# A change to a kernel

A Trainium2 kernel in Tile. Each change is traced through the code before it is run; then its result is given, and at the end why.

## The inputs

From the reference program:

~~~python
D_MODEL = 1024
BATCH = 1
SEQ = 512
DEPTH = 1
CHUNK = 64
D_MIX = D_MODEL
D_LRU = D_MIX // 2
D_SGU = D_MIX - D_LRU
LRU_HEADS = 8
LRU_HEAD_DIM = D_LRU // LRU_HEADS
CONV_WIDTH = 4
LRU_C = 8.0
SGU_HEADS = 8
SGU_HEAD_DIM = D_SGU // SGU_HEADS
SGU_BLOCK = 128
N_GROUPS = 4
EXPERTS_PER_GROUP = 8
N_EXPERTS = N_GROUPS * EXPERTS_PER_GROUP
TOP_K = 2
D_EXPERT = D_MODEL // 2
MOE_BLOCK = 512
EPS = 1e-6
kernel_name = "hybrid_rglru_gmlp_hmoe_block"
_drawn_inputs = setup_inputs
def setup_inputs(seed: int = 0) -> dict:
    key = jax.random.key(seed)
    ks = jax.random.split(key, 32)
    f32 = jnp.float32
    L = DEPTH
    nrm = lambda k, shape, scale: jax.random.normal(k, shape, f32) * scale
    gain = lambda k, shape: 1.0 + 0.01 * jax.random.normal(k, shape, f32)
    base = jax.random.uniform(ks[10], (L, D_LRU), f32, 0.9, 0.999) ** (1.0 / LRU_C)
    lru_lambda = jnp.log(base) - jnp.log1p(-base)
    return {
        "x": nrm(ks[0], (BATCH, SEQ, D_MODEL), 1.0),
        "c": nrm(ks[1], (BATCH, D_MODEL), 1.0),
        "ada_w": nrm(ks[2], (L, D_MODEL, 6 * D_MODEL), D_MODEL ** -0.5),
        "ada_b": nrm(ks[3], (L, 6 * D_MODEL), 0.01),
        "norm1_g": gain(ks[4], (L, D_MODEL)),
        "w_in": nrm(ks[5], (L, D_MODEL, 2 * D_MIX), D_MODEL ** -0.5),
        "conv_w": nrm(ks[6], (L, CONV_WIDTH, D_LRU), CONV_WIDTH ** -0.5),
        "conv_b": nrm(ks[7], (L, D_LRU), 0.01),
        "gate_a_w": nrm(ks[8], (L, LRU_HEADS, LRU_HEAD_DIM, LRU_HEAD_DIM), LRU_HEAD_DIM ** -0.5),
        "gate_a_b": nrm(ks[9], (L, D_LRU), 0.01),
        "gate_i_w": nrm(ks[11], (L, LRU_HEADS, LRU_HEAD_DIM, LRU_HEAD_DIM), LRU_HEAD_DIM ** -0.5),
        "gate_i_b": nrm(ks[12], (L, D_LRU), 0.01),
        "lru_lambda": lru_lambda,
        "sgu_ln_g": gain(ks[13], (L, D_SGU)),
        "sgu_ln_b": nrm(ks[14], (L, D_SGU), 0.01),
        "sgu_w": nrm(ks[15], (L, SGU_HEADS, SGU_BLOCK, SGU_BLOCK), SGU_BLOCK ** -0.5),
        "sgu_b": gain(ks[16], (L, SGU_HEADS, SGU_BLOCK)),
        "w_out": nrm(ks[17], (L, D_MIX, D_MODEL), D_MIX ** -0.5),
        "norm2_g": gain(ks[18], (L, D_MODEL)),
        "router_group_w": nrm(ks[19], (L, D_MODEL, N_GROUPS), D_MODEL ** -0.5),
        "router_group_b": nrm(ks[20], (L, N_GROUPS), 0.01),
        "router_expert_w": nrm(ks[21], (L, D_MODEL, N_EXPERTS), D_MODEL ** -0.5),
        "router_expert_b": nrm(ks[22], (L, N_EXPERTS), 0.01),
        "expert_w1": nrm(ks[23], (L, N_EXPERTS, D_MODEL, D_EXPERT), D_MODEL ** -0.5),
        "expert_w3": nrm(ks[24], (L, N_EXPERTS, D_MODEL, D_EXPERT), D_MODEL ** -0.5),
        "expert_w2": nrm(ks[25], (L, N_EXPERTS, D_EXPERT, D_MODEL), D_EXPERT ** -0.5),
        "final_g": gain(ks[26], (D_MODEL,)),
    }
def setup_inputs(seed=0):
    import zlib
    import numpy as np
    out = dict(_drawn_inputs(seed))
    spreads = {}
    factors = {'norm1_g': 12.86,
     'conv_b': 28.624,
     'gate_a_b': 64.0,
     'gate_i_b': 195.792,
     'sgu_ln_g': 200.0,
     'sgu_ln_b': 200.0,
     'sgu_b': 64.0,
     'norm2_g': 35.219,
     'router_group_b': 29.417,
     'router_expert_b': 118.173,
     'final_g': 164.374}
    for name, (base, spread) in spreads.items():
        noise = np.random.default_rng([zlib.crc32(name.encode()), seed]).standard_normal(out[name].shape)
        drawn = base * np.exp(spread * noise) if base else spread * noise
        out[name] = __import__('jax').numpy.asarray(drawn.astype(out[name].dtype))
    for name, factor in factors.items():
        out[name] = (out[name] * factor).astype(out[name].dtype)
    return out
~~~

## The kernel

This version passes the check below. Parts that the changes do not touch are left out, as marked.

~~~python
import numpy as np
import concourse.bass as bass
import concourse.tile as tile
from concourse import mybir
from concourse._compat import with_exitstack
from contextlib import ExitStack
F32 = mybir.dt.float32
F32R = mybir.dt.float32r
BF = mybir.dt.bfloat16
I32 = mybir.dt.int32
AF = mybir.ActivationFunctionType
OP = mybir.AluOpType
AX = mybir.AxisListType
P = 128
S, D, KD = 512, 1024, 8
NT = S // P
E, F, FC = 32, 512, 4
SLOT = 64
NP = E // 2
OVER_AT = 7
FB, FA = 4, 3
NOVER = S * 2 // (SLOT + 1)
WP, WQ = 5, 2
WARM = 18
EPS = 1e-6
@with_exitstack
def trunk(ctx, tc, a, out):
    nc = tc.nc
    sync, act, pool, dve, pe = nc.sync, nc.scalar, nc.gpsimd, nc.vector, nc.tensor
    ctx.enter_context(tc.manual_schedule(engines={mybir.EngineType.SP}))
    const = ctx.enter_context(tc.tile_pool(name="const", bufs=1))
    wp = ctx.enter_context(tc.tile_pool(name="wp", bufs=WP))
    small = ctx.enter_context(tc.tile_pool(name="small", bufs=2))
    psum = ctx.enter_context(tc.tile_pool(name="psum", bufs=2, space=bass.MemoryType.PSUM))
    ft = ctx.enter_context(tc.tile_pool(name="ft", bufs=2))
    front = ctx.enter_context(ExitStack())
    fp = front.enter_context(tc.tile_pool(name="fp", bufs=1))
    mixer = ctx.enter_context(ExitStack())
    fa = mixer.enter_context(tc.tile_pool(name="fa", bufs=1, side="right"))
    ring = ["h", "y", "c"]
    turn = [0]
    def bank(tag=None, shape=(P, 512), dt=F32):
        if tag is None:
            tag = ring[turn[0] % 3]
            turn[0] += 1
        return psum.tile(list(shape), dt, name=tag)
    def wtile(shape):
        return wp.tile(list(shape), F32, name="w8")
    def w8r():
        return ft.tile([P, 2, 2, 512], F32R, name="w8r", bufs=4)
    def t4(shape):
        return ft.tile(list(shape), F32, name="w8r", bufs=4)
    def t2(shape):
        return ft.tile(list(shape), F32, name="t2", bufs=6)
    def l8(dt=F32):
        return const.tile([P, 4, S], dt, name="l8", bufs=5)
    def split(hi, lo, src):
        act.activation(hi, src, AF.Copy)
        dve.tensor_tensor(lo, src, hi.bitcast(F32), op=OP.subtract)
    def three(o, w, x, first, last):
        pe.matmul(o, w[0], x[0], start=first, stop=False)
        pe.matmul(o, w[1], x[0], start=False, stop=False)
        pe.matmul(o, w[0], x[1], start=False, stop=last)
    def rep(v, n):
        return v.rearrange("p (a o) -> p a o", o=1).to_broadcast([P, v.shape[1], n])
    off = {}
    rows = []
    def load_rows(q, tile_, items):
        n = 0
        for name, ap in items:
            ap = ap.rearrange("(k p) -> k p", p=P)
            k = ap.shape[0]
            q.dma_start(tile_[n:n + k], ap)
            off[name] = n
            n += k
        return n
    by_hand = ctx.enter_context(ExitStack())
    by_hand.enter_context(tc.manual_schedule())
    rows_a = fa.tile([P, P], F32, name="rows_a")
    rows_b = fa.tile([P, P], F32, name="rows_b")
    pool.memset(rows_a, 0.0)
    pool.memset(rows_b, 0.0)
    rows_c = fa.tile([KD, P], F32, name="rows_c")
    x2 = const.tile([P, NT, D], F32, name="x2")
# ... lines 85 to 89 left out
    jp = fa.tile([P, P], F32, name="jp")
    pool.iota(jp, pattern=[[1, P]], base=0, channel_multiplier=-1, allow_small_or_imprecise_dtypes=True)
    ident = const.tile([P, P], F32, name="ident")
    dve.tensor_scalar(ident, jp, 0.0, None, op0=OP.is_equal)
    identr = const.tile([P, P], F32R, name="identr")
    dve.tensor_copy(identr, ident)
    before = fp.tile([P, P], BF, name="before")
    dve.tensor_scalar(before, jp, 0.0, None, op0=OP.is_gt)
    ones = fp.tile([P, P], BF, name="ones")
    dve.memset(ones, 1.0)
    onesf = fa.tile([P, 64], F32, name="onesf")
    dve.memset(onesf, 1.0)
    pidx = fa.tile([P, P], F32, name="pidx")
    pool.iota(pidx, pattern=[[0, P]], base=0, channel_multiplier=1, allow_small_or_imprecise_dtypes=True)
    slot = const.tile([P, P], F32, name="slot")
    pool.iota(slot, pattern=[[1, P]], base=1, channel_multiplier=0, allow_small_or_imprecise_dtypes=True)
    eidx = fp.tile([P, 1, E], F32, name="eidx")
    pool.iota(eidx, pattern=[[0, 1], [1, E]], base=0, channel_multiplier=0, allow_small_or_imprecise_dtypes=True)
    gidx = fp.tile([P, 4, 8], F32, name="gidx")
    pool.iota(gidx, pattern=[[1, 4], [0, 8]], base=0, channel_multiplier=0, allow_small_or_imprecise_dtypes=True)
    half = const.tile([P, 4], F32, name="half")
    for c in range(4):
        dve.tensor_scalar(half[:, c:c + 1], pidx[:, :1], 64.0, None, op0=OP.is_ge if c % 2 else OP.is_lt)
    onesq = fp.tile([P, P], F32, name="onesq")
    dve.memset(onesq, 1.0)
    quad = fa.tile([P, P], F32, name="quad")
# ... lines 116 to 118 left out
    eps = const.tile([P, 1], F32, name="eps")
# ... lines 120 to 123 left out
    class Ada:
        def __init__(self, pieces):
            self.pieces, self.sum = pieces, quad
        def load(self):
            n = len(self.pieces)
            step = (self.pieces[1] - self.pieces[0]) if n > 1 else 0
            w = a["ada_w"][0]
            self.w = []
            for kk in range(2):
                t = wtile((P, 4, 512))
                for q in range(n):
                    f = 512 // n
                    sync.dma_start(t[:, :, q * f:(q + 1) * f],
                                   w.rearrange("(k p) f -> p k f", p=P)[:, 4 * kk:4 * kk + 4,
                                                                       self.pieces[q]:self.pieces[q] + f])
                self.w.append(t)
        def mm(self, kk=None):
            if kk != 1:
                self.ps = bank("m")
            for k in range(KD) if kk is None else range(4 * kk, 4 * kk + 4):
                j = k % 4
                pe.matmul(self.ps[32 * j:32 * j + 32], crep[:, k, :], self.w[k // 4][:, j, :],
                          start=(k < 4), stop=(k >= 4), tile_position=(0, 32 * j))
            if kk != 0:
                self.m = t2((P, 512))
                act.activation(self.m, self.ps, AF.Copy)
        def add(self, eng):
            self.m, self.sum = t2((P, 512)), onesq
            if eng is dve:
                for k in range(KD):
                    w = self.w[k // 4][:, k % 4, :]
                    if k == 0:
                        dve.tensor_scalar(self.m, w, cond[:, 0:1], None, op0=OP.mult)
                    else:
                        dve.scalar_tensor_tensor(self.m, w, cond[:, k:k + 1], self.m, op0=OP.mult, op1=OP.add)
            else:
                for k in range(KD):
                    w = self.w[k // 4][:, k % 4, :]
                    act.activation(w, w, AF.Copy, scale=cond[:, k:k + 1])
                a, b = self.w
                pool.tensor_tensor(a, a, b, op=OP.add)
                pool.tensor_tensor(a[:, 0:2], a[:, 0:2], a[:, 2:4], op=OP.add)
                pool.tensor_tensor(self.m, a[:, 0], a[:, 1], op=OP.add)
        def columns(self):
            ps = bank("m", (P, 4))
            for q in range(4):
                pe.matmul(ps[:, q:q + 1], self.m[:, q * P:(q + 1) * P], self.sum[:, 0:1], start=True, stop=True)
            return ps
        def row(self, t):
            ps = bank("m")
            pe.matmul(ps, self.sum, self.m, start=True, stop=True)
            dve.tensor_tensor(t, ps, t, op=OP.add)
    class Block:
        def __init__(self, src):
            self.src, self.raw, self.r = src, [], []
        def load(self, kk):
            raw = wtile((P, 4, 512))
            sync.dma_start(raw, self.src[:, 4 * kk:4 * kk + 4, :])
            self.raw.append(raw)
        def split(self, k):
            raw = self.raw[k // 4][:, k % 4]
            if k % 2 == 0:
                self.parts = w8r()
            hi, lo = self.parts[:, k % 2, 0], self.parts[:, k % 2, 1]
            act.activation(hi, raw, AF.Copy)
            self.r.append((hi, lo))
            return lambda: dve.tensor_tensor(lo, raw, hi.bitcast(F32), op=OP.subtract)
    unit = [Ada((256 * q, 1024 + 256 * q)) for q in range(4)]
    unit += [Ada((2048,)), Ada((2560,))]
# ... lines 193 to 204 left out
    def spread(t, ap):
        sync.dma_start(t, bass.AP(tensor=ap.tensor, offset=ap.offset, ap=[[0, P], [1, t.shape[1]]]))
    sbb = fa.tile([P, 4, P], F32, name="sbb")
    src = a["sgu_b"][0].rearrange("(c h) i -> h c i", h=2)
    for h in range(2):
        s = src[h]
        sync.dma_start(sbb[64 * h:64 * h + 64],
                       bass.AP(tensor=s.tensor, offset=s.offset, ap=[[0, 64]] + [list(q) for q in s.ap]))
    for kk in range(2):
        b_v.load(kk)
    unit[4].load()
    gw = []
    for name in ("gate_a_w", "gate_i_w"):
        t = fa.tile([P, 4, P], F32, name=name)
        pool.memset(t, 0.0)
        src = a[name][0].rearrange("(c h) d e -> h d c e", h=2)
        for h in range(2):
            sync.dma_start(t[64 * h:64 * h + 64, :, 64 * h:64 * h + 64], src[h])
        gw.append(t)
    g1b = fp.tile([P, D], F32, name="g1b")
    spread(g1b, a["ada_b"][0, 2048:3072])
# ... lines 226 to 233 left out
    wr = fp.tile([P, KD, 40], F32, name="wr")
# ... lines 235 to 237 left out
    rb = fp.tile([P, 40], F32, name="rb")
# ... lines 239 to 241 left out
    g2b = const.tile([P, D], F32, name="g2b")
# ... lines 243 to 250 left out
    def rstd_of(ms):
        n = ms.shape[1]
        v = small.tile([P, n], F32, name=f"rs_v{n}")
        r = small.tile([P, n], F32, name=f"rs_r{n}")
        t = small.tile([P, n], F32, name=f"rs_t{n}")
# ... lines 256 to 261 left out
        dve.tensor_tensor(r, r, t, op=OP.mult)
        return r
    cond = fp.tile([P, KD], F32, name="cond")
    act.activation(cond, ident[:, 0:KD], AF.Silu)
    pt = bank("m", (P, KD))
    pe.transpose(pt, rows_c, ident[0:KD, 0:KD])
    act.activation(cond, pt, AF.Silu)
    crep = fa.tile([P, KD, 32], F32, name="crep")
    dve.tensor_copy(crep, rep(cond, 32))
    warm = fa.tile([P, 1], F32, name="warm")
    act.activation(warm, ident[:, 0:1], AF.Sqrt)
    def keep_warm(n):
        pt = bank("m", (P, P))
        for i in range(n):
            pe.matmul(pt, ident, ident, start=True, stop=True)
    keep_warm(WARM)
    cols_a = const.tile([P, P], F32, name="cols_a")
    cols_b = fa.tile([P, P], F32, name="cols_b")
    def ca(name, k, n=1):
        return cols_a[:, off[name] + k:off[name] + k + n]
    def cb_(name, k):
        return cols_b[:, off[name] + k:off[name] + k + 1]
    ss = fp.tile([P, NT], F32, name="ss")
    hl = const.tile([P, KD, S], F32R, name="b16l")
    hh = const.tile([P, KD, S], F32R, name="b16h")
# ... lines 287 to 289 left out
    def norm1(t):
        if t == 0:
            dve.scalar_tensor_tensor(xns[t], x2[:, t, :], 1.0 / D, x2[:, t, :], op0=OP.mult, op1=OP.mult,
                                     accum_out=ss[:, t:t + 1])
        else:
            act.activation(xns[t], x2[:, t, :], AF.Square, scale=1.0 / 32.0, accum_out=ss[:, t:t + 1])
        dve.tensor_scalar(xns[t], x2[:, t, :], rstd_of(ss[:, t:t + 1]), None, op0=OP.mult)
    def turn1(t):
        for kk in range(2):
            pt = bank(shape=(P, 4, P))
            for q in range(4):
                pe.transpose(pt[:, q, :], xns[t][:, (4 * kk + q) * P:(4 * kk + q + 1) * P], ident)
            turns.append(pt)
    def turned1(t):
        act.activation(hT[0][:, :, t * P:(t + 1) * P], turns[2 * t], AF.Copy)
        dve.tensor_copy(hT[1][:, :, t * P:(t + 1) * P], turns[2 * t + 1])
    s1 = const.tile([P, 2, KD], F32, name="s1")
    s2c = const.tile([P, 2, KD], F32, name="s2c")
    def modulate(u, q, s, gain, bias):
        ps = u.columns()
        t = small.tile([P, 2], F32, name="modt")
        dve.scalar_tensor_tensor(t, ps[:, 2:4], 1.0, ca("ada", bias + 8 + 2 * q, 2), op0=OP.add, op1=OP.add)
        dve.tensor_tensor(s[:, 1, 2 * q:2 * q + 2], ps[:, 0:2], ca("ada", bias + 2 * q, 2), op=OP.add)
        dve.tensor_tensor(s[:, 0, 2 * q:2 * q + 2], t, ca(gain, 2 * q, 2), op=OP.mult)
    def normed(k):
        hs = [(j, hT[j // 4][:, j % 4, :], s1[:, 0, j:j + 1], s1[:, 1, j:j + 1]) for j in (k, k + 1)]
        for j, h, g, b in hs:
            act.activation(hh[:, j, :], h, AF.Identity, scale=g, bias=b)
        for j, h, g, b in hs:
            dve.tensor_scalar(h, h, g, b, op0=OP.mult, op1=OP.add)
            dve.tensor_tensor(hl[:, j, :], h, hh[:, j, :].bitcast(F32), op=OP.subtract)
# ... lines 321 to 323 left out
    def high_to(n):
        while done[0] < min(n, len(flat)):
            b, k = flat[done[0]]
            rest.append(b.split(k))
            done[0] += 1
    def low():
        while rest:
            rest.pop(0)()
    def split_to(n):
        while done[0] < min(n, len(flat)):
            high_to(done[0] + 1)
            low()
    def proj_step(b, k, ps, cs=range(4)):
        w, x = b.r[k], (hh[:, k, :], hl[:, k, :])
        for n, (i, j) in enumerate(((0, 0), (1, 0), (0, 1))):
            for c in cs:
                sl = slice(c * P, (c + 1) * P)
                lhs, rhs = (x[j][:, sl], w[i]) if b is b_v else (w[i][:, sl], x[j])
                pe.matmul(ps[c], lhs, rhs, start=(k == 0 and n == 0), stop=(k == KD - 1 and n == 2))
    def banks4():
        return [bank() for c in range(4)]
    norm1(0)
    turn1(0)
# ... lines 347 to 349 left out
    pt = bank("m", (P, P))
    pe.transpose(pt, rows_a, ident)
    dve.tensor_copy(cols_a, pt)
    turned1(0)
# ... lines 354 to 367 left out
    ps = banks4()
# ... lines 369 to 383 left out
    pt = bank("m", (P, P))
    pe.transpose(pt, rows_b, ident)
    dve.tensor_copy(cols_b, pt)
    sw = [t2((P, 4, P)) for i in range(2)]
    for i in range(2):
        act.dma_start(sw[i], a["sgu_w"][0].rearrange("h i j -> i h j")[:, 4 * i:4 * i + 4, :])
# ... lines 390 to 396 left out
    split_to(12)
    by_hand.close()
    xr = l8()
    for c in range(4):
        act.activation(xr[:, c, :], ps[c], AF.Copy)
    wT = fa.tile([P, 8, P], F32, name="wT")
    for hp in range(2):
        pt = bank("m", (P, 4, P))
        for q in range(4):
            pe.transpose(pt[:, q, :], sw[hp][:, q, :], ident)
        dve.tensor_copy(wT[:, 4 * hp:4 * hp + 4, :], pt)
    dve.memset(wT[64:P, :, 0:64], 0.0)
    lam = cols_b[:, off["lam"]:off["lam"] + 4]
    sp = fa.tile([P, 10, 4], F32, name="sp")
# ... lines 411 to 427 left out
    hb = fa.tile([P, 8], F32, name="hb")
    dve.tensor_scalar(hb, cols_b[:, off["gab"]:off["gab"] + 8], 0.5, None, op0=OP.mult)
    xc = l8()
    def conv(c):
        dve.tensor_scalar(xc[:, c, :], xr[:, c, :], cb_("cw", 12 + c), cb_("cb", c), op0=OP.mult, op1=OP.add)
        for s in range(1, 4):
            dve.scalar_tensor_tensor(xc[:, c, s:], xr[:, c, :S - s], cb_("cw", 4 * (3 - s) + c), xc[:, c, s:],
                                     op0=OP.mult, op1=OP.add)
# ... lines 436 to 461 left out
    for c in range(4):
        for i, t in enumerate((ra, ia)):
            ps = bank("m")
            pe.matmul(ps, gw[i][:, c, :], xc[:, c, :], start=True, stop=True)
            act.activation(t[:, c, :], ps, AF.Sigmoid, bias=cb_('gab' if i==0 else 'gib', c))
    mv = fa.tile([P, NT, 2], F32, name="mv")
    for t in range(NT):
        st = small.tile([P, 6], F32, name="bst")
# ... lines 470 to 476 left out
    def lru_a(c):
        q, al, xi = t2s[c], ra[:, c, :], ia[:, c, :]
        dve.scalar_tensor_tensor(q, al, 1.0, q, op0=OP.add, op1=OP.mult)
        pool.tensor_scalar(al, q, -1.0, 1.0, op0=OP.mult, op1=OP.add)
        dve.tensor_tensor(xi, xi, xc[:, c, :], op=OP.mult)
        dve.scalar_tensor_tensor(q, al, 1.0, q, op0=OP.add, op1=OP.mult)
        act.activation(q, q, AF.Sqrt)
    def lru_b(c):
        q, al, xi = t2s[c], ra[:, c, :], ia[:, c, :]
        dve.tensor_tensor(xi, xi, q, op=OP.mult)
        dve.tensor_tensor_scan(xi, al, xi, 0.0, op0=OP.mult, op1=OP.add)
    ps = banks4()
# ... lines 489 to 506 left out
    for c in range(4):
        g = t2((P, S))
        act.activation(g, ps[c], AF.Gelu_apprx_tanh)
        gs.append(g)
    for c in range(4):
        lru_b(c)
# ... lines 513 to 517 left out
    ps = banks4()
# ... lines 519 to 529 left out
    split_to(36)
    yy.append([l8(F32R), l8(F32R)])
    for c in range(4):
        g = t2((P, S))
        act.activation(g, ps[c], AF.Gelu_apprx_tanh)
        sT = bank("m", (P, NT, P))
        for t in range(NT):
            for h in range(2):
                hd = 2 * c + h
                pe.matmul(sT[64 * h:64 * h + 64, t, :], vn[:, t, hd * 64:hd * 64 + 64], wT[:, hd, :],
                          start=True, stop=True, tile_position=(0, 64 * h))
        sv = t2((P, NT, P))
        dve.scalar_tensor_tensor(sv, sT, cb_("lng", c),
                                 sbb[:, c, :].rearrange("p (o i) -> p o i", o=1).to_broadcast([P, NT, P]),
                                 op0=OP.mult, op1=OP.add)
        dve.tensor_tensor(g, g, sv.rearrange("p t i -> p (t i)"), op=OP.mult)
        split(yy[1][0][:, c, :], yy[1][1][:, c, :], g)
    mixer.close()
    wq = ctx.enter_context(tc.tile_pool(name="wq", bufs=WQ, side="right"))
    nh = const.tile([P, NT, D], F32R, name="b16h")
    nl = const.tile([P, NT, D], F32R, name="b16l")
    def out_step(hf, t, k, ps):
        y, sl = yy[k // 4], slice(t * P, (t + 1) * P)
        three(ps, (y[0][:, k % 4, sl], y[1][:, k % 4, sl]), b_o[hf].r[k], k == 0, k == KD - 1)
    def out_add(hf, t, ps):
        cs = slice(hf * 512, (hf + 1) * 512)
        mx = t2((P, 512))
        dve.tensor_tensor(mx, ps, g1b[:, cs], op=OP.mult)
        dve.tensor_tensor(x2[:, t, cs], x2[:, t, cs], mx, op=OP.add)
    ss2 = fp.tile([P, NT, 2], F32, name="ss2")
    xTs = [[None, None] for t in range(NT)]
    def turned(hf, t):
        cs = slice(hf * 512, (hf + 1) * 512)
        pt = bank("m", (P, 4, P))
        for q in range(4):
            k = 4 * hf + q
            pe.transpose(pt[:, q, :], x2[:, t, k * P:(k + 1) * P], ident)
        xTs[t][hf] = t2((P, 4, P))
        act.activation(nl[:, t, cs], x2[:, t, cs], AF.Square, scale=1.0 / 32.0, accum_out=ss2[:, t, hf:hf + 1])
        act.activation(xTs[t][hf], pt, AF.Copy)
    ps = banks4()
    for k in range(KD):
# ... lines 572 to 587 left out
    a2, sh2 = s2c[:, 0], s2c[:, 1]
    brep = [t2((P, 4, P)) for kk in range(2)]
    for kk in range(2):
        dve.tensor_copy(brep[kk], rep(sh2[:, 4 * kk:4 * kk + 4], P))
    def logit_bias():
        ps = bank("m", (P, 40))
        for k in range(KD):
            pe.matmul(ps, brep[k // 4][:, k % 4, :], wr[:, k, :], start=(k == 0), stop=(k == KD - 1))
        dve.tensor_tensor(rb, ps, rb, op=OP.add)
        for k in range(KD):
            pool.tensor_scalar(wr[:, k, :], wr[:, k, :], a2[:, k:k + 1], None, op0=OP.mult)
    lg = fp.tile([P, NT, 40], F32, name="lg")
    rs2 = [None] * NT
    chosen = fp.tile([P, NT, E], BF, name="chosen")
    ohs = fp.tile([P, NT, 2, E], F32, name="ohs")
    gtop = fp.tile([P, NT, 8], F32, name="gtop")
    etop = fp.tile([P, NT, 8], F32, name="etop")
    rank = const.tile([P, NT, E], F32, name="rank")
    g4b = const.tile([P, 2, NT, 4 * SLOT], F32R, name="l8", bufs=5)
    lps = [None] * NT
    def logits(t, hf):
        if hf == 0:
            lps[t] = bank("m", (P, 40))
        for k in range(4 * hf, 4 * hf + 4):
            pe.matmul(lps[t], xTs[t][hf][:, k % 4, :], wr[:, k, :], start=(k == 0), stop=(k == KD - 1))
        if hf == 0:
            return
        s2 = small.tile([P, 1], F32, name="s2")
        dve.tensor_tensor(s2, ss2[:, t, 0:1], ss2[:, t, 1:2], op=OP.add)
        r = rstd_of(s2)
        rs2[t] = r
        dve.scalar_tensor_tensor(lg[:, t, :], lps[t], r, rb, op0=OP.mult, op1=OP.add)
        act.activation(nh[:, t, :], x2[:, t, :], AF.Copy, scale=r)
    def route(t):
        gl, el = lg[:, t, 0:8], lg[:, t, 8:40]
        gi = small.tile([P, 8], mybir.dt.uint32, name="gi")
        ei = small.tile([P, 8], mybir.dt.uint32, name="ei")
        other = small.tile([P, 4, 8], F32, name="other")
# ... lines 626 to 634 left out
    def ranks(t):
        ps = bank("m", (P, E))
        for tt in range(t):
            pe.matmul(ps, ones, chosen[:, tt, :], start=(tt == 0), stop=False)
        pe.matmul(ps, before, chosen[:, t, :], start=(t == 0), stop=True)
        dve.scalar_tensor_tensor(rank[:, t, :], ps, 1.0, chosen[:, t, :], op0=OP.add, op1=OP.mult)
        onehot(g4b[:, 0, t:t + 1, :], rank[:, t:t + 1, 0:4], 4, SLOT)
    def parts(t):
        for hf in range(2):
            cs = slice(hf * 512, (hf + 1) * 512)
            dve.scalar_tensor_tensor(nl[:, t, cs], x2[:, t, cs], rs2[t], nh[:, t, cs].bitcast(F32), op0=OP.mult,
                                     op1=OP.subtract)
    def onehot(g, rk, ne, ns):
        n = g.shape[1]
        dve.tensor_tensor(g.rearrange("p t (e i) -> p t e i", e=ne),
                          slot[:, :ns].rearrange("p (a b i) -> p a b i", a=1, b=1).to_broadcast([P, n, ne, ns]),
                          rk.rearrange("p t (e o) -> p t e o", o=1).to_broadcast([P, n, ne, ns]), op=OP.is_equal)
        return g
    g4s = [g4b[:, q % 2] for q in range(E // 4)]
    def gather0(t, i=None):
        if i is None:
            gather0(t, 0)
            gather0(t, 1)
        else:
            src = (nh, nl)[i]
            for k in range(KD):
                pe.matmul(acc[k // 2][:, k % 2, :], src[:, t, k * P:(k + 1) * P], g4s[0][:, t, :],
                          start=(t == 0 and i == 0 and k % 2 == 0), stop=(t == NT - 1 and i == 1),
                          skip_group_check=True)
    def scale_shift(o, ps, k):
        if k % 2:
            dve.tensor_scalar(o, ps, a2[:, k:k + 1], sh2[:, k:k + 1], op0=OP.mult, op1=OP.add)
        else:
            act.activation(o, ps, AF.Identity, scale=a2[:, k:k + 1], bias=sh2[:, k:k + 1])
    turned(0, 0)
    logit_bias()
    by_hand = ExitStack()
    by_hand.enter_context(tc.manual_schedule())
    for t in range(NT):
        ps = bank("h")
        for k in range(KD):
            out_step(1, t, k, ps)
            if k == 1 and t > 0:
                turned(1, t - 1)
            if k == 2 and t > 1:
                ranks(t - 2)
                parts(t - 2)
            if k == 4 and t > 0:
                logits(t - 1, 0)
                logits(t - 1, 1)
                route(t - 1)
            if k == 7 and t == NT - 1:
                logits(t, 0)
            if k == 6 and t < NT - 1:
                turned(0, t + 1)
        out_add(1, t, ps)
    ranks(NT - 2)
    parts(NT - 2)
    acc = [bank(tag, (P, 2, 4 * SLOT)) for tag in ("c", "c", "y", "y")]
    gather0(0, 0)
    turned(1, NT - 1)
    gather0(0, 1)
    logits(NT - 1, 1)
    gather0(1)
    gather0(2)
    route(NT - 1)
    ranks(NT - 1)
    parts(NT - 1)
    gather0(NT - 1)
    xT4b = [const.tile([P, KD, 4 * SLOT], F32, name="l8", bufs=5) for q in range(2)]
    xT4s = [xT4b[q % 2] for q in range(E // 4)]
    for k in range(KD):
        scale_shift(xT4s[0][:, k, :], acc[k // 2][:, k % 2, :], k)
    unit[11].row(g2b[:, 512:1024])
    by_hand.close()
    gd = fp.tile([P, NT, 4], F32, name="gd")
    gsum = fp.tile([P, NT], F32, name="gsum")
    wt = fp.tile([P, 5, NT], F32, name="wt")
    dve.tensor_tensor(gd, lg[:, :, 0:4], gtop[:, :, 0:1].to_broadcast([P, NT, 4]), op=OP.subtract)
    act.activation(gd, gd, AF.Exp)
    dve.tensor_tensor(wt[:, 0], etop[:, :, 1], etop[:, :, 0], op=OP.subtract)
    act.activation(wt[:, 0], wt[:, 0], AF.Exp)
    dve.tensor_reduce(gsum, gd, axis=AX.X, op=OP.add)
    dve.tensor_scalar(wt[:, 1], wt[:, 0], 1.0, None, op0=OP.add)
    dve.tensor_tensor(wt[:, 1], wt[:, 1], gsum, op=OP.mult)
    dve.reciprocal(wt[:, 3], wt[:, 1])
    dve.tensor_tensor(wt[:, 4], wt[:, 3], wt[:, 0], op=OP.mult)
    for i in range(2):
        dve.tensor_tensor(ohs[:, :, i, :], ohs[:, :, i, :], rep(wt[:, 3 + i], E), op=OP.mult)
    dve.tensor_tensor(ohs[:, :, 0, :], ohs[:, :, 0, :], ohs[:, :, 1, :], op=OP.add)
    wtp = const.tile([P, NT, 2, E], F32R, name="wtp")
    act.activation(wtp[:, :, 0, :], ohs[:, :, 0, :], AF.Copy)
    dve.tensor_tensor(wtp[:, :, 1, :], ohs[:, :, 0, :], wtp[:, :, 0, :].bitcast(F32), op=OP.subtract)
    ps = bank("m", (P, E))
    for tt in range(NT):
        pe.matmul(ps, ones, chosen[:, tt, :], start=(tt == 0), stop=(tt == NT - 1))
    nb = t2((P, 3, E))
    count = nb[:, 2]
    dve.tensor_copy(count, ps)
    dve.tensor_scalar(nb[:, 0], count, SLOT + 0.5, None, op0=OP.is_ge)
    for j in range(1, (S - SLOT + P - 1) // P):
        dve.tensor_scalar(nb[:, 1], count, SLOT + j * P + 0.5, None, op0=OP.is_ge)
        dve.tensor_tensor(nb[:, 0], nb[:, 0], nb[:, 1], op=OP.add)
    dve.memset(nb[:, 1], 1.0)
    upto = const.tile([P, 2, E], F32, name="upto")
    dve.tensor_tensor_scan(upto[:, 1], nb[:, 1], nb[:, 0], 0.0, op0=OP.mult, op1=OP.add)
    dve.tensor_tensor(upto[:, 0], upto[:, 1], nb[:, 0], op=OP.subtract)
    n_over = const.tile([P, 1], I32, name="n_over")
    dve.tensor_copy(n_over, upto[:, 1, E - 1:E])
    over_le = t2((P, NOVER, E))
    dve.tensor_tensor(over_le, upto[:, 1:2, :].to_broadcast([P, NOVER, E]),
                      rep(slot[:, 0:NOVER], E), op=OP.is_lt)
    over_e = fp.tile([P, NOVER], F32, name="over_e")
    dve.tensor_reduce(over_e, over_le, axis=AX.X, op=OP.add)
    over_id = const.tile([P, NOVER], I32, name="over_id")
    dve.tensor_scalar(over_id, over_e, E - 1.0, None, op0=OP.min)
    def gather_units(g, xT, ks):
        n = g.shape[2]
        hold = {}
        def unit(k, part):
            if part == 0:
                if k % 2 == 0 or "ps" not in hold:
                    hold["ps"] = bank("m", (P, 2, n))
                hold[k] = hold["ps"][:, k % 2, :]
            for t in (0, 1) if part == 0 else (2, 3):
                for i, src in enumerate((nh, nl)):
                    pe.matmul(hold[k], src[:, t, k * P:(k + 1) * P], g[:, t, :],
                              start=(t == 0 and i == 0), stop=(t == NT - 1 and i == 1))
            if part == 1:
                scale_shift(xT[:, k, :], hold[k], k)
        return [(lambda k=k, part=part: unit(k, part)) for k in ks for part in range(2)]
    ex = None
    def combine_units(cT, yh, yl):
        def unit(t, hf):
            cs = slice(hf * 512, (hf + 1) * 512)
            ps = bank("c")
            pe.matmul(ps, cT[:, t, :], yh[:, cs], start=True, stop=False)
            pe.matmul(ps, cT[:, t, :], yl[:, cs], start=False, stop=True)
            dve.tensor_tensor(x2[:, t, cs], x2[:, t, cs], ps, op=OP.add)
        return [(lambda t=t, hf=hf: unit(t, hf)) for hf in range(2) for t in range(NT)]
    def transposed_onehot(g, cT):
        pt = bank("m", (P, NT, P), F32R)
        for t in range(NT):
            pe.transpose(pt[:, t, :], g[:, t, :], identr)
        act.activation(cT, pt.bitcast(F32), AF.Copy)
    def hidden_t(gt):
        pt = bank("m", (P, FC, P))
        for q in range(FC):
            pe.transpose(pt[:, q, :], gt[:, q * P:(q + 1) * P], ident)
        gT = ex.tile([P, FC, P], F32, name="gT")
        act.activation(gT, pt, AF.Copy)
        return gT
    def expert_out(mm, yh, yl):
        for hf in range(2):
            y = bank("y")
            cs = slice(hf * 512, (hf + 1) * 512)
            mm(y, hf)
            yf = t2((P, 512))
            dve.tensor_tensor(yf, y, g2b[:, cs], op=OP.mult)
            split(yh[:, cs], yl[:, cs], yf)
    yb = const.tile([P, 2, D], F32R, name="l8", bufs=5)
    front.close()
    ex = ctx.enter_context(tc.tile_pool(name="ex", bufs=2))
    nload = [0]
    def slot8(shape):
        turn = nload[0] % (WP + WQ + 5)
        nload[0] += 1
        if turn < WP:
            return wtile(shape)
        if turn < WP + WQ:
            return wq.tile(list(shape), F32, name="w8q")
        if turn < WP + WQ + 4:
            return t4(shape)
        return const.tile(list(shape), F32, name="l8", bufs=5)
    def weights(src, n, f):
        r = []
        for kk in range(src.shape[0] // (n * P)):
            t = slot8((P, n, f))
            sync.dma_start(t, src.rearrange("(k p) f -> p k f", p=P)[:, n * kk:n * kk + n, :])
            r += [t[:, q, :] for q in range(n)]
        return r
    def weights2(name, pr, cs=slice(0, F)):
        r = [[], []]
        src = a[name][0, 2 * pr:2 * pr + 2].rearrange("e (k p) f -> p e k f", p=P)
        for kk in range(src.shape[2] // 2):
            t = slot8((P, 2, 2, F))
            for j in range(2):
                sync.dma_start(t[:, j], src[:, j, 2 * kk:2 * kk + 2, cs])
                r[j] += [t[:, j, q, :] for q in range(2)]
        return r
    def pair(pr, early, before_y, after):
        w1 = weights2("expert_w1", pr)
        w3 = weights2("expert_w3", pr)
        w2 = [weights2("expert_w2", pr, slice(hf * F, (hf + 1) * F)) for hf in range(2)]
        sl = slice((pr % 2) * 2 * SLOT, (pr % 2 + 1) * 2 * SLOT)
        g, xT = g4s[pr // 2][:, :, sl], xT4s[pr // 2][:, :, sl]
        def up(w):
            h = bank("h")
            for k in range(KD):
                for j in range(2):
                    pe.matmul(h[64 * j:64 * j + 64], xT[:, k, 64 * j:64 * j + 64], w[j][k],
                              start=(k == 0), stop=(k == KD - 1), tile_position=(0, 64 * j))
            return h
        h1 = up(w1)
        s = t2((P, F))
        act.activation(s, h1, AF.Silu)
        ps = bank("m", (P, 2, 2))
        for t in range(NT):
            pe.matmul(ps, g[:, t, :], wtp[:, t, :, 2 * pr:2 * pr + 2], start=(t == 0), stop=(t == NT - 1))
        ws = small.tile([P, 5], F32, name="ws")
        dve.scalar_tensor_tensor(ws[:, 0:4], ps.rearrange("p a b -> p (a b)"), 1.0, half, op0=OP.mult, op1=OP.mult,
                                 accum_out=ws[:, 4:5])
        cT = ex.tile([P, NT, P], F32R, name="cT")
        transposed_onehot(g, cT)
        for u in early:
            u()
        h3 = up(w3)
        gt = t2((P, F))
        dve.scalar_tensor_tensor(gt, s, ws[:, 4:5], h3, op0=OP.mult, op1=OP.mult)
        for u in before_y:
            u()
        gT = hidden_t(gt)
        for u in after:
            u()
        yh, yl = yb[:, 0], yb[:, 1]
        def mm(y, hf):
            for q in range(FC):
                for j in range(2):
                    pe.matmul(y[64 * j:64 * j + 64], gT[:, q, 64 * j:64 * j + 64], w2[hf][j][q],
                              start=(q == 0), stop=(q == FC - 1), tile_position=(0, 64 * j))
        expert_out(mm, yh, yl)
        return combine_units(cT, yh, yl)
    spare = [x.rearrange("p (h k) s -> p h (k s)", h=2) for x in xT4b]
    over_i = const.tile([P, 1], F32, name="over_i")
    def over_block(number, i):
        me = small.tile([P, 2, E], F32, name="me")
        v = small.tile([P, 8], F32, name="ov")
        dve.tensor_scalar(me[:, 0], upto[:, 0], over_i, None, op0=OP.is_le)
        dve.scalar_tensor_tensor(me[:, 0], upto[:, 1], over_i, me[:, 0], op0=OP.is_gt, op1=OP.mult)
        e = nc.values_load(over_id[0:1, number], engines=[mybir.EngineType.SP], min_val=0, max_val=E - 1)
        w1, w3, w2 = [weights(a[name][0, bass.ds(e, 1)].rearrange("e d f -> (e d) f"), n, f)
                      for name, n, f in (("expert_w1", 4, F), ("expert_w3", 4, F), ("expert_w2", 2, D))]
        dve.scalar_tensor_tensor(me[:, 1], upto[:, 0], 1.0, me[:, 0], op0=OP.mult, op1=OP.mult,
                                 accum_out=v[:, 1:2])
        dve.tensor_tensor(v[:, 2:3], over_i, v[:, 1:2], op=OP.subtract)
        dve.tensor_scalar(v[:, 2:3], v[:, 2:3], float(P), float(SLOT), op0=OP.mult, op1=OP.add)
        dve.tensor_scalar(over_i, over_i, 1.0, None, op0=OP.add)
        for t in range(NT):
            dve.scalar_tensor_tensor(me[:, 1], rank[:, t, :], 1.0, me[:, 0], op0=OP.mult, op1=OP.mult,
                                     accum_out=v[:, 4 + t:5 + t])
        dve.tensor_scalar(v[:, 4:8], v[:, 4:8], v[:, 2:3], None, op0=OP.subtract)
        g = g4b[:, i, :, 0:P]
        onehot(g, rep(v[:, 4:8], 1), 1, P)
        ps = bank("m", (P, 2, E))
        for t in range(NT):
            pe.matmul(ps, g[:, t, :], wtp[:, t, :, :], start=(t == 0), stop=(t == NT - 1))
        ws = small.tile([P, 2, E], F32, name="wso")
        wc = small.tile([P, 1], F32, name="wco")
        dve.scalar_tensor_tensor(ws, ps, 1.0,
                                 me[:, 0].rearrange("p (o e) -> p o e", o=1).to_broadcast([P, 2, E]),
                                 op0=OP.mult, op1=OP.mult, accum_out=wc)
        cT = ex.tile([P, NT, P], F32R, name="cT")
        transposed_onehot(g, cT)
        xe = spare[i][:, 0]
        for hf in range(2):
            cs = slice(hf * 512, (hf + 1) * 512)
            ps = bank("c")
            for t in range(NT):
                pe.matmul(ps, g[:, t, :], nh[:, t, cs], start=(t == 0), stop=False)
                pe.matmul(ps, g[:, t, :], nl[:, t, cs], start=False, stop=(t == NT - 1))
            act.activation(xe[:, cs], ps, AF.Copy)
        xT = spare[i][:, 1].rearrange("p (k s) -> p k s", k=KD)
        for k in range(KD):
            pt = bank("m", (P, P))
            pe.transpose(pt, xe[:, k * P:(k + 1) * P], ident)
            scale_shift(xT[:, k, :], pt, k)
        hs = []
        for w in (w1, w3):
            h = bank("h")
            for k in range(KD):
                pe.matmul(h, xT[:, k, :], w[k], start=(k == 0), stop=(k == KD - 1))
            hs.append(h)
        s = t2((P, F))
        act.activation(s, hs[0], AF.Silu)
        gt = t2((P, F))
        dve.scalar_tensor_tensor(gt, s, wc, hs[1], op0=OP.mult, op1=OP.mult)
        gT = hidden_t(gt)
        yh, yl = yb[:, 0], yb[:, 1]
        def mm(y, hf):
            for q in range(FC):
                pe.matmul(y, gT[:, q, :], w2[q][:, hf * F:(hf + 1) * F], start=(q == 0), stop=(q == FC - 1))
        expert_out(mm, yh, yl)
        for u in combine_units(cT, yh, yl):
            u()
    comb = []
    by_hand = ExitStack()
    by_hand.enter_context(tc.manual_schedule(engines={mybir.EngineType.PE}))
    for pr in range(NP):
        q = pr // 2
        if q + 1 < E // 4:
            if pr % 2 == 0:
                onehot(g4s[q + 1], rank[:, :, 4 * q + 4:4 * q + 8], 4, SLOT)
            gath = gather_units(g4s[q + 1], xT4s[q + 1], range(4 * (pr % 2), 4 * (pr % 2) + 4))
        else:
            gath = []
        fill = []
        for i in range(8):
            fill += comb[i:i + 1] + gath[i:i + 1]
        n = max(0, len(fill) - FB - FA)
        comb = pair(pr, fill[:n], fill[n:n + FB], fill[n + FB:])
        if pr == OVER_AT:
            by_hand.close()
            for u in comb:
                u()
            comb = []
            n = nc.values_load(n_over[0:1, :], min_val=0, max_val=NOVER)
            dve.memset(over_i, 0.0)
            with tc.If(n > 0):
                over_block(slice(0, 1), (pr // 2) % 2)
            n_more = n
            by_hand.enter_context(tc.manual_schedule(engines={mybir.EngineType.PE}))
    by_hand.close()
    for u in comb:
        u()
    dve.memset(over_i, 1.0)
    nload[0] = 0
    with tc.For_i(1, n_more, 1) as i:
        over_block(bass.ds(i, 1), 0)
    fg = spare[1][:, 0]
    ap = a["final_g"]
    act.dma_start(fg, bass.AP(tensor=ap.tensor, offset=ap.offset, ap=[[0, P], [1, D]]))
    fin = [spare[0][:, 0], spare[0][:, 1], spare[1][:, 1]]
    o = out[0].rearrange("(t p) d -> p t d", p=P)
    for t in range(NT):
        y = fin[t % 3]
        s2 = small.tile([P, 1], F32, name="s2")
        act.activation(y, x2[:, t, :], AF.Square, scale=1.0 / 32.0, accum_out=s2)
        r = rstd_of(s2)
        dve.scalar_tensor_tensor(y, x2[:, t, :], r, fg, op0=OP.mult, op1=OP.mult)
        sync.dma_start(o[:, t, :], y)
_INS = ["x", "c", "ada_w", "ada_b", "norm1_g", "w_in", "conv_w", "conv_b", "gate_a_w", "gate_a_b", "gate_i_w",
        "gate_i_b", "lru_lambda", "sgu_ln_g", "sgu_ln_b", "sgu_w", "sgu_b", "w_out", "norm2_g", "router_group_w",
        "router_group_b", "router_expert_w", "router_expert_b", "expert_w1", "expert_w3", "expert_w2", "final_g"]
def kernel(**inputs):
    import concourse.bacc as bacc
    from concourse.bass_utils import run_bass_kernel_spmd
    nc = bacc.Bacc("TRN2", target_bir_lowering=False, num_devices=1)
    arrays, aps = {}, {}
    for name in _INS:
        v = np.ascontiguousarray(inputs[name])
        arrays[f"in_{name}"] = v
        aps[name] = nc.dram_tensor(f"in_{name}", v.shape, mybir.dt.from_np(v.dtype), kind="ExternalInput").ap()
    out = nc.dram_tensor("out_0", (1, S, D), F32, kind="ExternalOutput").ap()
    with tile.TileContext(nc) as tc:
        trunk(tc, aps, out)
    r = run_bass_kernel_spmd(nc, [arrays], core_ids=[0])
    return r.results[0]["out_0"]
~~~

## The check

Each version is built for the chip and then run in the instruction-level simulator with its race detector on. The run must end, and the outputs must be finite and agree with the reference within bounds. A version can fail by a data race, a semaphore race, a deadlock, NaN or inf, wrong values, a read of memory that it has not written, or a refusal by the build. The simulator fills memory that was never written with NaN and refuses most reads of bytes that still belong to an earlier tile. Tile gives a tile its slot at its first write; tiles of one tag take their slots in the order in which the code first writes them, while other ready work may be reordered; a deadlock over slots is found when the kernel is built.

## Change 1, to the kernel above

~~~diff
--- before.py
+++ after.py
@@ -822,10 +822,12 @@
                 sync.dma_start(t[:, j], src[:, j, 2 * kk:2 * kk + 2, cs])
                 r[j] += [t[:, j, q, :] for q in range(2)]
         return r
-    def pair(pr, early, before_y, after):
+    def pair(pr, early, before_y, after, before_w2=None):
         w1 = weights2("expert_w1", pr)
         w3 = weights2("expert_w3", pr)
-        w2 = [weights2("expert_w2", pr, slice(hf * F, (hf + 1) * F)) for hf in range(2)]
+        def load2():
+            return [weights2("expert_w2", pr, slice(hf * F, (hf + 1) * F)) for hf in range(2)]
+        w2 = None if before_w2 else load2()
         sl = slice((pr % 2) * 2 * SLOT, (pr % 2 + 1) * 2 * SLOT)
         g, xT = g4s[pr // 2][:, :, sl], xT4s[pr // 2][:, :, sl]
         def up(w):
@@ -856,6 +858,9 @@
         gT = hidden_t(gt)
         for u in after:
             u()
+        if before_w2:
+            before_w2()
+            w2 = load2()
         yh, yl = yb[:, 0], yb[:, 1]
         def mm(y, hf):
             for q in range(FC):
@@ -866,14 +871,11 @@
         return combine_units(cT, yh, yl)
     spare = [x.rearrange("p (h k) s -> p h (k s)", h=2) for x in xT4b]
     over_i = const.tile([P, 1], F32, name="over_i")
-    def over_block(number, i):
+    def over_slots(i):
         me = small.tile([P, 2, E], F32, name="me")
         v = small.tile([P, 8], F32, name="ov")
         dve.tensor_scalar(me[:, 0], upto[:, 0], over_i, None, op0=OP.is_le)
         dve.scalar_tensor_tensor(me[:, 0], upto[:, 1], over_i, me[:, 0], op0=OP.is_gt, op1=OP.mult)
-        e = nc.values_load(over_id[0:1, number], engines=[mybir.EngineType.SP], min_val=0, max_val=E - 1)
-        w1, w3, w2 = [weights(a[name][0, bass.ds(e, 1)].rearrange("e d f -> (e d) f"), n, f)
-                      for name, n, f in (("expert_w1", 4, F), ("expert_w3", 4, F), ("expert_w2", 2, D))]
         dve.scalar_tensor_tensor(me[:, 1], upto[:, 0], 1.0, me[:, 0], op0=OP.mult, op1=OP.mult,
                                  accum_out=v[:, 1:2])
         dve.tensor_tensor(v[:, 2:3], over_i, v[:, 1:2], op=OP.subtract)
@@ -885,6 +887,8 @@
         dve.tensor_scalar(v[:, 4:8], v[:, 4:8], v[:, 2:3], None, op0=OP.subtract)
         g = g4b[:, i, :, 0:P]
         onehot(g, rep(v[:, 4:8], 1), 1, P)
+        return g, xT4b[i][:, :, 0:P], me
+    def over_gather(g, xT, me):
         ps = bank("m", (P, 2, E))
         for t in range(NT):
             pe.matmul(ps, g[:, t, :], wtp[:, t, :, :], start=(t == 0), stop=(t == NT - 1))
@@ -895,19 +899,26 @@
                                  op0=OP.mult, op1=OP.mult, accum_out=wc)
         cT = ex.tile([P, NT, P], F32R, name="cT")
         transposed_onehot(g, cT)
-        xe = spare[i][:, 0]
+        xe = []
         for hf in range(2):
             cs = slice(hf * 512, (hf + 1) * 512)
             ps = bank("c")
             for t in range(NT):
                 pe.matmul(ps, g[:, t, :], nh[:, t, cs], start=(t == 0), stop=False)
                 pe.matmul(ps, g[:, t, :], nl[:, t, cs], start=False, stop=(t == NT - 1))
-            act.activation(xe[:, cs], ps, AF.Copy)
-        xT = spare[i][:, 1].rearrange("p (k s) -> p k s", k=KD)
-        for k in range(KD):
-            pt = bank("m", (P, P))
-            pe.transpose(pt, xe[:, k * P:(k + 1) * P], ident)
-            scale_shift(xT[:, k, :], pt, k)
+            xe.append(t2((P, 512)))
+            act.activation(xe[hf], ps, AF.Copy)
+        for hf in range(2):
+            pt = bank("m", (P, 4, P))
+            for q in range(4):
+                pe.transpose(pt[:, q, :], xe[hf][:, q * P:(q + 1) * P], ident)
+            for q in range(4):
+                scale_shift(xT[:, 4 * hf + q, :], pt[:, q, :], 4 * hf + q)
+        return wc, cT
+    def over_block(number, xT, wc, cT):
+        e = nc.values_load(over_id[0:1, number], engines=[mybir.EngineType.SP], min_val=0, max_val=E - 1)
+        w1, w3, w2 = [weights(a[name][0, bass.ds(e, 1)].rearrange("e d f -> (e d) f"), n, f)
+                      for name, n, f in (("expert_w1", 4, F), ("expert_w3", 4, F), ("expert_w2", 2, D))]
         hs = []
         for w in (w1, w3):
             h = bank("h")
@@ -941,25 +952,26 @@
         for i in range(8):
             fill += comb[i:i + 1] + gath[i:i + 1]
         n = max(0, len(fill) - FB - FA)
-        comb = pair(pr, fill[:n], fill[n:n + FB], fill[n + FB:])
+        early, mid = fill[:n], None
         if pr == OVER_AT:
-            by_hand.close()
-            for u in comb:
-                u()
-            comb = []
-            n = nc.values_load(n_over[0:1, :], min_val=0, max_val=NOVER)
+            n_over_v = nc.values_load(n_over[0:1, :], min_val=0, max_val=NOVER)
             dve.memset(over_i, 0.0)
-            with tc.If(n > 0):
-                over_block(slice(0, 1), (pr // 2) % 2)
-            n_more = n
-            by_hand.enter_context(tc.manual_schedule(engines={mybir.EngineType.PE}))
+            over = over_slots(q % 2)
+            held = []
+            early.append(lambda: held.extend(over_gather(*over)))
+            def mid():
+                by_hand.close()
+                with tc.If(n_over_v > 0):
+                    over_block(slice(0, 1), over[1], *held)
+                by_hand.enter_context(tc.manual_schedule(engines={mybir.EngineType.PE}))
+        comb = pair(pr, early, fill[n:n + FB], fill[n + FB:], mid)
     by_hand.close()
     for u in comb:
         u()
-    dve.memset(over_i, 1.0)
     nload[0] = 0
-    with tc.For_i(1, n_more, 1) as i:
-        over_block(bass.ds(i, 1), 0)
+    with tc.For_i(1, n_over_v, 1) as i:
+        g, xT, me = over_slots(0)
+        over_block(bass.ds(i, 1), xT, *over_gather(g, xT, me))
     fg = spare[1][:, 0]
     ap = a["final_g"]
     act.dma_start(fg, bass.AP(tensor=ap.tensor, offset=ap.offset, ap=[[0, P], [1, D]]))
~~~

### Trace

1. Hunks in order.
- `pair` gains `before_w2`. With it, the `expert_w2` loads (`slot8` ring, SP queue) move after `after`.
- `over_block` splits. `over_slots` keeps `me`, `v`, `over_i` and `g4b[:, i, :, 0:P]`, and returns `xT4b[i][:, :, 0:P]`.
- `over_gather` takes the `wso`, `wco` and `cT` tiles, PSUM tags "m" and "c", two new `t2` tiles for `xe`, and transposes in `(P, 4, P)` banks.
- The new `over_block` keeps the expert loads, hidden layer and combine.
- In the pair loop at `pr == OVER_AT`, `over_slots` runs before `pair`, `over_gather` is appended to `early`, and `mid` closes the manual schedule, runs the `If` and reopens it.
- The flush of `comb` and `memset(over_i, 1.0)` go. The final loop calls all three functions.

2. `over_i`. `dve.memset(over_i, 0.0)` now precedes an unconditional `over_slots`, which ends its index work with `over_i + 1`. After pair 7 it is 1.0 whether or not the `If` is taken. The first trip of `For_i(1, n_over_v, 1)` therefore reads 1.0, and the next reads 2.0. The removed memset is replaced by that add. Closed.

3. With zero overflow blocks, does the unconditional part yield NaN? `upto` is all 0, so `me[:, 0]` = (0<=0)*(0>0) = 0. `v[:, 1]` = 0, `v[:, 2]` = 64, and `v[:, 4:8]` = 0-64 = -64. `slot` holds 1..128, so `g` is zero everywhere. The gather is then zero and `scale_shift` gives finite values that nobody reads. Closed.

4. Does `g` overwrite something live? At `pr` = 7, q = 3 and `over_slots(1)` writes `g4b[:, 1, :, 0:128]`. Pair 7's `sl` is 128..256 of the same half. Columns 0..128 belong to pair 6, whose `g` readers (the `ws` matmuls and `transposed_onehot`) were issued earlier. Pair 7's `onehot` guard `pr % 2 == 0` is false, and its gathers read `g4s[4]` = `g4b[:, 0]`. `xT4b[1][:, :, 0:128]` is likewise pair 6's half, read by its two `up` calls. The running gathers write `xT4b[0]`. Pair 8's `onehot` on `g4b[:, 1]` comes later in the code and is a tracked dependency. No conflict.

5. Names. `held` is filled by the lambda inside `early`, before `mid` unpacks `*held` as `wc, cT`. `over[1]` is `xT`. `w2` in `mm` is a closure variable assigned before `expert_out`. `early` is a slice, so the append does not touch `fill`. These all resolve.

6. `slot8` ring around the `If`. Pair 7 takes 4 tiles for w1 and 4 for w3. The block in the `If` takes 2+2+2 = 6, then w2 takes 4. The pair's w1 and w3 readers precede `mid` in the code, so ring slots wait only for earlier readers. No fault found there. `yb` is written by the `If` block and read by its own combine before pair 7's `expert_out` rewrites it. Pair 6's combine units, which read the old `yb`, all sit in `early`, `before_y` and `after`, ahead of `mid`.

7. `cT`: how many are alive? `ex` has `bufs=2`, and both `cT = ex.tile([P, NT, P], F32R, name="cT")` lines share the tag. Pair 6 returns `combine_units(cT, yh, yl)`, eight units that read its `cT`, and these run during pair 7. In pair 7 the order is: its own `cT`, `transposed_onehot(g, cT)`, then `for u in early`. Thus cT6 holds one slot and cT7 takes the other, which cT5 left (its units ran in pair 6). The appended `over_gather` then first writes a third `cT`. Is cT6 finished by then?

8. Count the fill. `comb` has 2*NT = 8 units. `gath` has four values of k times 2 = 8. `fill` alternates c0 g0 c1 g1 ... c7 g7, 16 entries. n = 16 - FB - FA = 16 - 7 = 9. `early` = c0 g0 c1 g1 c2 g2 c3 g3 c4, then `over_gather`. `fill[9:13]` = g4 c5 g5 c6, and `after` = g6 c7 g7. So c5, c6 and c7 read cT6 after `over_gather` in the code. The slot for the over `cT` is released only after c7's matmuls.

9. Can PE still get to c7? PE is under `manual_schedule(engines={mybir.EngineType.PE})`, which is not closed until `mid`, after `after`. PE therefore issues in code order: all of `over_gather`, then `h3`, then c5 and onward. The remaining question is whether any PE instruction inside `over_gather` or after it, before c7, needs the blocked write.

10. Follow tag "m", which has 2 banks: four tags h, y, c, m with `bufs=2` make the eight. The g3 unit completes k = 5, so no gather bank is held open. In `over_gather`: `ps` (P, 2, E) takes bank A; `transposed_onehot`'s `pt` takes bank B. Its only reader is `act.activation(cT, pt.bitcast(F32), AF.Copy)`, the first write of the over `cT`, which waits for cT6's slot. The `hf` = 0 transpose bank takes A, once the `wso` product has read it. The `hf` = 1 bank needs B, which is not released until that activation runs.

11. The cycle: the PE transpose for `hf` = 1 waits for bank B; bank B waits for the ACT copy into the over `cT`; that copy waits for the release of cT6; cT6 waits for c5, c6 and c7, which lie behind the transpose in fixed PE order. ScalarE reordering does not help, since the copy itself lacks a slot. cT7 cannot free the other slot either, because its combine units run only in pair 8. The old code avoided this: the over `cT` came after all of pair 7, when cT6 was done and cT7's units had been flushed.

12. Remaining places. The `xe` tiles add two `t2` requests among six buffers. While `over_gather` runs, `s` of pair 7 is held and older `t2` tiles such as pair 6's `yf` drain without help from later PE work; no second fault is needed. `over_gather` bank "c" tiles follow c4, whose add on VectorE is free to run. In the `For_i` body, PE is not under manual order and each trip uses one `cT`, so that part does not meet the cycle.

13. Forecast: values, initialisation and operands trace correctly, but the third live `cT` in a two-slot tag, with pair 6's last three combine units behind it on an ordered PE queue, closes a cycle on every schedule. The slot search at build should report it as a deadlock, before any run.

Verdict before the run: it deadlocks (chance of passing: 5 in 100).

### Result

The version deadlocked.

~~~text
DeadlockException: Deadlock detected!
Tile cT_3492 (needed by I-3498, InstActivation from kernel.py::779) is waiting for a slot of tag 'cT' (without tag= or offset=, a tile's tag is its name) of pool 'ex' (bufs=2); all of that tag's slots are held by cT_3230, cT_3438.
Tile m_3576 (needed by I-3577, InstMatmult from kernel.py::783) is waiting for a slot of tag 'm' (without tag= or offset=, a tile's tag is its name) of pool 'psum' (bufs=2); all of that tag's slots are held by m_3493, m_3558.
If the tiles on a line above must be live at the same time, raise bufs= for their tag or give some of them another tag.
  line 1000, in kernel: with tile.TileContext(nc) as tc:
~~~

## Trying a fix

Steps 7 to 11 found it. `cT_3230` fits cT6, `cT_3438` cT7 and `cT_3492` the over tile; `m_3493` and `m_3558` are banks B and A, and `m_3576` is the `hf` = 1 bank. The append to `early` set it off; behind c7, cT6 is free, and `bufs=2` suffices.

~~~diff
--- before.py
+++ after.py
@@ -953,5 +953,5 @@
             fill += comb[i:i + 1] + gath[i:i + 1]
         n = max(0, len(fill) - FB - FA)
-        early, mid = fill[:n], None
+        after, mid = fill[n + FB:], None
         if pr == OVER_AT:
             n_over_v = nc.values_load(n_over[0:1, :], min_val=0, max_val=NOVER)
@@ -959,5 +959,5 @@
             over = over_slots(q % 2)
             held = []
-            early.append(lambda: held.extend(over_gather(*over)))
+            after.append(lambda: held.extend(over_gather(*over)))
             def mid():
                 by_hand.close()
@@ -965,5 +965,5 @@
                     over_block(slice(0, 1), over[1], *held)
                 by_hand.enter_context(tc.manual_schedule(engines={mybir.EngineType.PE}))
-        comb = pair(pr, early, fill[n:n + FB], fill[n + FB:], mid)
+        comb = pair(pr, fill[:n], fill[n:n + FB], after, mid)
     by_hand.close()
     for u in comb:
~~~

All of c0 to c7 now precede `over_gather` on PE, so the over `cT` takes cT6's slot beside cT7, and `If` readers free it before pair 8. Pair 7's `s` and `gt` have had their last readers, which also eases `t2`. No space is added. The risk is a second fault, hidden until now, in the `If` inside `pair`: tiles such as `gT` live across it, or the `slot8` order around it. Chance of passing: 84 in 100.

The patched version passed the check.

The pass confirms that the later `over_gather` clears the deadlock and that no second fault shows in the check; it was not run on a chip. The patch cures the fault. The first try misread one name: "`m_3576` is the `hf` = 1 bank" is false, as `hidden_t` asks for it. The tile in bank A, `m_3558`, is g4's. Given up is the overflow gather ahead of `h3`.

## Why change 1 failed

The third live `cT` is the root, but the PSUM half of the cycle closes later than the trace and the try say. The copy into that tile is also what empties its "m" bank, so one bank stays held. Both `hf` transposes pass through the other bank, and `h3` uses tag "h". Then g4 opens a bank for k = 6 and 7 together, released only after g7. `hidden_t(gt)` next finds both banks held, and behind it stand g6, c7, the last reader of cT6, and g7.

With `over_gather` at the end of `after`, c7 and g7 come first in PE order, so the copy needs no later PE work. Before the change the overflow block stood after `pair` and after the flush of `comb`, which protected these lines. The rule, slots per tag with PE in code order, comes from the code and the message.

On a chip. The build stops while the instructions are being ordered, so no program exists and nothing reaches a chip.

The trace in hindsight. Steps 7 to 9 decided it and hold. Step 10 is false: "The `hf` = 1 bank needs B". A slot is taken from whichever is free, and A is reusable once `scale_shift` has read it; counting instruction ids puts both `hf` transposes before g4's bank. Step 11 is false: "the PE transpose for `hf` = 1 waits for bank B", and "c5, c6 and c7, which lie behind the transpose". The blocked transpose is the one in `hidden_t`; c5 and c6 precede it, and c7 alone of the combine units is behind. The failing build left steps 2 and 3 unsettled. The patched version's values agree with the reference, but the run does not report how many overflow blocks there were, so zero blocks in step 3 rests on the trace.

To carry over. When a block moves into an ordered PE stream, count the live tiles of each tag at its first write and find where the last reader of the oldest stands; then follow the PSUM bank that the blocked copy holds to the next request that no free slot can meet, counting banks kept open by split units.
